# A change to a kernel

A Trainium2 kernel in Tile. Each change is traced through the code before it is run; then its result is given, and at the end why.

## The inputs

From the reference program:

~~~python
D_MODEL = 1024
BATCH = 1
SEQ = 2048
DEPTH = 1
MIX_WIDTH = D_MODEL
ATTN_WIDTH = MIX_WIDTH // 2
SSM_WIDTH = MIX_WIDTH - ATTN_WIDTH
HEAD_DIM = 64
N_Q_HEADS = ATTN_WIDTH // HEAD_DIM
N_KV_HEADS = 2
KV_GROUP = N_Q_HEADS // N_KV_HEADS
WINDOW = 128
BLOCK = 128
ROPE_THETA = 500000.0
ROT_DIM = HEAD_DIM // 4
SSM_GROUP_CH = 16
N_SSM_GROUPS = SSM_WIDTH // SSM_GROUP_CH
SSM_STATE = 64
DT_MIN = 0.001
DT_MAX = 0.1
D_FF = 128 * ((8 * D_MODEL // 3 + 127) // 128)
CONV_WIDTH = 3
NORM_EPS = 1e-5
Q_COLS = N_Q_HEADS * HEAD_DIM
KV_COLS = N_KV_HEADS * HEAD_DIM
IN_COLS = Q_COLS + 2 * KV_COLS + SSM_WIDTH
MASK_VALUE = -1e30
kernel_name = "hybrid_swa_sink_s5_convffn"
_first_inputs = setup_inputs
_narrow_inputs = setup_inputs
~~~

The reference program's inputs, by name, type and shape:

~~~text
x: float32 [1, 2048, 1024]
ln1_g: float32 [1, 1024]
w_in: float32 [1, 1024, 1280]
b_in: float32 [1, 1280]
sinks: float32 [1, 8]
lam_re: float32 [1, 32, 64]
lam_im: float32 [1, 32, 64]
log_step: float32 [1, 32]
ssm_b_re: float32 [1, 32, 64, 16]
ssm_b_im: float32 [1, 32, 64, 16]
ssm_c_re: float32 [1, 32, 16, 64]
ssm_c_im: float32 [1, 32, 16, 64]
ssm_d: float32 [1, 32, 16]
w_glu: float32 [1, 512, 512]
b_glu: float32 [1, 512]
g_attn: float32 [1, 512]
g_ssm: float32 [1, 512]
w_out: float32 [1, 1024, 1024]
ln2_g: float32 [1, 1024]
w_up: float32 [1, 1024, 5632]
conv_w: float32 [1, 3, 5632]
conv_b: float32 [1, 5632]
w_down: float32 [1, 2816, 1024]
lnf_g: float32 [1024]
~~~

## The kernel

This version passes the check below. Parts that the changes do not touch are left out, as marked.

~~~python
from contextlib import ExitStack
import numpy as np
import concourse.bass as bass
import concourse.tile as tile
from concourse import mybir
from concourse._compat import with_exitstack
F32 = mybir.dt.float32
F32R = mybir.dt.float32r
U32 = mybir.dt.uint32
AF = mybir.ActivationFunctionType
ALU = mybir.AluOpType
AX = mybir.AxisListType
P = 128
L = 2048
D = 1024
NB = L // P
KT = D // P
DH = 64
NH = 8
NKV = 2
QC, KC, SW = 512, 128, 512
G, PST, CH = 32, 64, 16
T = 8
NCH = L // T
DF = 2816
NF = DF // P
HT, HF = L // 2, L // 4
EPS = 1e-5
NEG = -1e30
C_IDN, C_MQ, C_MC, C_ONE = 0, 128, 256, 384
C_DM = C_ONE + 2
C_N = C_DM + CH
C_SH = C_N
C_ALL = C_SH + 1024
def constants():
# ... lines 36 to 47 left out
    inv = (500000.0 ** (-np.arange(8) * 2.0 / 16)).astype(np.float32)
    ang = np.arange(L, dtype=np.float32)[:, None] * inv[None]
    cos, sin = np.cos(ang.astype(np.float64)), np.sin(ang.astype(np.float64))
    rope = np.stack([np.concatenate([cos, cos], -1), np.concatenate([-sin, sin], -1)], 1)
    rope = rope.reshape(NB, P, 2, 16).transpose(1, 0, 2, 3)
    return c, np.ascontiguousarray(rope.astype(np.float32))
def f(ap):
    return ap.bitcast(F32)
@with_exitstack
def trunk(ctx, tc, a, out):
    nc = tc.nc
    V, S, Q, E, Y = nc.vector, nc.scalar, nc.gpsimd, nc.tensor, nc.sync
    PS = bass.MemoryType.PSUM
    DR = bass.MemoryType.DRAM
    def pool(stack, name, bufs=1, **kw):
        return stack.enter_context(tc.tile_pool(name=name, bufs=bufs, reuse_waits="tile", **kw))
    cst = pool(ctx, "cst", side="right")
    sm = pool(ctx, "sm", 4, side="right")
    dr = ctx.enter_context(tc.tile_pool(name="dr", bufs=1, space=DR))
    ps = pool(ctx, "ps", 1, space=PS)
    def bank(nm, shape):
        return ps.tile(shape, F32, name=nm, bufs=2 if nm in ("ps", "pz") else 1)
    cc = cst.tile([P, C_N], F32, name="cc")
    idn = cc[:, C_IDN:C_IDN + P]
    ones = cc[:, C_ONE:C_ONE + 2]
    mhalf = cst.tile([P, 4], F32, name="mhalf")
    Q.memset(mhalf, -0.5)
    cw = cst.tile([P, 6 * NF], F32, name="cw")
    cb = cst.tile([P, 2 * NF], F32, name="cb")
    rad = cst.tile([P, 2, G], F32, name="rad")
    GB = 2
    NJ = G // GB
    us_d = dr.tile([G * CH, T, NCH], F32, name="us_d")
    ys_d = dr.tile([G * CH, T, NCH], F32, name="ys_d")
    tb_d = dr.tile([NJ, P, 4, NCH], F32, name="tb_d")
    m_d = dr.tile([NJ, P, 2, 2, GB, P], F32, name="m_d")
    d_d = dr.tile([NJ // 2, P, 2, 2 * GB, P], F32, name="d_d")
    qk_d = dr.tile([NB, P, 24, DH], F32, name="qk_d")
    v_d = dr.tile([NB, P, 4, NKV, DH], F32, name="v_d")
    h_d = dr.tile([NB, P, D], F32, name="h_d")
    h2_d = dr.tile([4, P, KT, HF], F32, name="h2_d")
    act_d = dr.tile([NB // 2, P, NF, 2 * P], F32, name="act_d")
    def bcast(src, n):
        return src.rearrange("(o n) -> o n", o=1).broadcast_to([P, n])
    def ts_(o, i, s1, o0, s2=None, o1=None, eng=None):
        (eng or V).tensor_scalar(out=o, in0=i, scalar1=s1, scalar2=s2, op0=o0, **({} if o1 is None else {"op1": o1}))
    def tt_(o, x, y, op, eng=None):
        (eng or V).tensor_tensor(out=o, in0=x, in1=y, op=op)
    def stt_(o, x, s, y, o0, o1):
        V.scalar_tensor_tensor(out=o, in0=x, scalar=s, in1=y, op0=o0, op1=o1)
    def rstd_of(ss, n):
        s4 = sm.tile([P, 4], F32, name="rs")
        v, y, t, r = (s4[:, i:i + 1] for i in range(4))
        ts_(v, ss, 1.0 / n, ALU.mult, EPS, ALU.add)
        tt_(y, v, mhalf[:, 0:1], ALU.pow, Q)
        stt_(t, y, v, y, ALU.mult, ALU.mult)
        stt_(r, t, -3.0, y, ALU.add, ALU.mult)
        return r
    def split(hi, lo, x, eng=None):
        S.copy(out=hi, in_=x)
        tt_(lo, x, f(hi), ALU.subtract, eng)
    left, right = ExitStack(), ExitStack()
    wp = pool(right, "wp", side="right")
    xa = pool(right, "xa", 2, side="right")
    wus = ExitStack()
    wu = pool(wus, "wu", side="right")
    sp = pool(left, "sp")
    tps = ExitStack()
    tp = pool(tps, "tp")
    ln1 = sp.tile([P, KT], F32, name="ln1")
    b_u = sp.tile([P, 4], F32, name="b_u")
    w_h = {n: pl.tile([P, KT, w], F32R, name=f"w{n}_h") for n, w, pl in (("u", SW, wu), ("q", 768, wp))}
    w_l = {n: pl.tile([P, KT, w], F32R, name=f"w{n}_l") for n, w, pl in (("u", SW, wu), ("q", 768, wp))}
    b_qkv = wp.tile([P, 768], F32, name="b_qkv")
    rope = wp.tile([P, NB, 2, 16], F32, name="rope")
    x_ts = {}
    def load_x(b):
        x_t = xa.tile([P, D], F32, name="x_t")
        Y.dma_start(out=x_t, in_=a["x"][0, b * P:(b + 1) * P, :])
        x_ts[b] = x_t
    raws = [xa.tile([P, SW], F32, name="u_t", bufs=4) for _ in range(4)]
    t = xa.tile([P, 24 * DH], F32, name="qx", bufs=1)
    raws += [t[:, i * SW:(i + 1) * SW] for i in range(3)] + [xa.tile([P, SW], F32, name="vx", bufs=1)]
    def load_w(n, k):
        c0, w = (768, SW) if n == "u" else (0, 768)
        raw = raws.pop(0) if raws else xa.tile([P, w], F32, name="qf")
        Y.dma_start(out=raw, in_=a["w_in"][0, k * P:(k + 1) * P, c0:c0 + w])
        if n == "u" and k in (3, 5, 7):
            S.activation(out=raw, in_=raw, func=AF.Copy, scale=ln1[:, k:k + 1])
            Q.tensor_copy(out=w_h[n][:, k, :], in_=raw)
            tt_(w_l[n][:, k, :], raw, f(w_h[n][:, k, :]), ALU.subtract, Q)
            return
        S.activation(out=w_h[n][:, k, :], in_=raw, func=AF.Copy, scale=ln1[:, k:k + 1])
        stt_(w_l[n][:, k, :], raw, ln1[:, k:k + 1], f(w_h[n][:, k, :]), ALU.mult, ALU.subtract)
    load_x(0)
    Y.dma_start(out=cc, in_=a["consts"][:, 0:C_N])
    Y.dma_start(out=ln1, in_=a["ln1_g"][0].rearrange("(k p) -> p k", p=P))
    S.mul(out=ln1, in_=ln1, mul=-0.5)
    load_w("u", 0)
    load_x(1)
    for k in range(1, KT):
        load_w("u", k)
    Y.dma_start(out=b_u, in_=a["b_in"][0, 768:].rearrange("(k p) -> p k", p=P))
    u_t = None
    def norm_in(g):
        hi = xa.tile([P, KT, 2 * P], F32R, name="hnT_hi")
        lo = xa.tile([P, KT, 2 * P], F32R, name="hnT_lo")
        for b in (2 * g, 2 * g + 1):
            if b not in x_ts:
                load_x(b)
            x_t = x_ts.pop(b)
            hn = xa.tile([P, D], F32, name="hn", bufs=1)
            ss = sm.tile([P, 1], F32, name="ss")
            dump = hn if g else tp.tile([P, D], F32, name="cn")
            S.activation(out=dump, in_=x_t, func=AF.Square, accum_out=ss)
            r = rstd_of(ss, D)
            ts_(hn, x_t, r, ALU.mult)
            for hf in range(2):
                pt = bank(("pp", "px", "po", "ps")[(b * 2 + hf) % 4] if g == 0 else "pp", [P, 4, P])
                for j in range(4):
                    k = hf * 4 + j
                    E.transpose(out=pt[:, j, :], in_=hn[:, k * P:(k + 1) * P], identity=idn)
                ks = slice(hf * 4, hf * 4 + 4)
                ts = slice((b % 2) * P, (b % 2 + 1) * P)
                split(hi[:, ks, ts], lo[:, ks, ts], pt)
        return hi, lo
    def proj_u(g, hi, lo):
        nonlocal u_t
        for j in range(4):
            pu = bank("pz", [P, 2 * P])
            cs = slice(j * P, (j + 1) * P)
            n = 0
            for k in range(KT):
                for l, r in ((w_h, hi), (w_h, lo), (w_l, hi)):
                    E.matmul(out=pu, lhsT=l["u"][:, k, cs], rhs=r[:, k, :], start=n == 0, stop=n == 3 * KT - 1)
                    n += 1
            if g % 2 == 0 and j == 0:
                u_t = [xa.tile([P, T, 64], F32, name="u_t", bufs=4) for _ in range(4)]
            S.activation(out=u_t[j][:, :, (g % 2) * 32:(g % 2 + 1) * 32].rearrange("p t k -> p k t"),
                         in_=pu.rearrange("p (k t) -> p k t", t=T), func=AF.Identity, bias=b_u[:, j:j + 1])
            if g % 2 == 1:
                c0 = (g // 2) * 64
                Y.dma_start(out=us_d[j * P:(j + 1) * P, :, c0:c0 + 64], in_=u_t[j])
    vlast = {}
    def proj_qkv(b, hi, lo):
        en = V if b >= NB - 2 else Q
        ts = slice((b % 2) * P, (b % 2 + 1) * P)
        pq = bank("pi", [P, 512])
        pkv = bank("ps", [P, 256])
        n = 0
        for k in range(KT):
            for l, r in ((hi, w_h), (hi, w_l), (lo, w_h)):
                st, sp_ = n == 0, n == 3 * KT - 1
                E.matmul(out=pq, lhsT=l[:, k, ts], rhs=r["q"][:, k, 0:512], start=st, stop=sp_)
                E.matmul(out=pkv, lhsT=l[:, k, ts], rhs=r["q"][:, k, 512:768], start=st, stop=sp_)
                n += 1
        qf = xa.tile([P, 768], F32, name="qf")
        stt_(qf[:, 0:QC], pq, 0.125, b_qkv[:, 0:QC], ALU.mult, ALU.add)
        tt_(qf[:, QC:768], pkv, b_qkv[:, QC:768], ALU.add)
        x = qf[:, 0:640].rearrange("p (h d) -> p h d", d=DH)
        ra = xa.tile([P, 10, 16], F32, name="ra", bufs=1)
        rb = xa.tile([P, 10, 16], F32, name="rb", bufs=1)
        rc, rs = (rope[:, b, i, :].rearrange("p (o d) -> p o d", o=1).broadcast_to([P, 10, 16]) for i in range(2))
        tt_(ra, x[:, :, 0:16], rc, ALU.mult, en)
        tt_(rb[:, :, 0:8], x[:, :, 8:16], rs[:, :, 0:8], ALU.mult, en)
        tt_(rb[:, :, 8:16], x[:, :, 0:8], rs[:, :, 8:16], ALU.mult, en)
        tt_(x[:, :, 0:16], ra, rb, ALU.add, en)
        qx = xa.tile([P, 24, DH], F32R, name="qx", bufs=1)
        q2 = qx[:, 0:16].rearrange("p (h x) d -> p h x d", x=2)
        k4 = qx[:, 16:].rearrange("p (v x y) d -> p v x y d", x=2, y=2)
        split(q2[:, :, 0], q2[:, :, 1], x[:, 0:8])
        for y in range(2):
            split(k4[:, :, 0, y], k4[:, :, 1, y], x[:, 8:10], en)
        Y.dma_start(out=qk_d[b], in_=f(qx))
        v = qf[:, 640:768].rearrange("p (h d) -> p h d", d=DH)
        vx = xa.tile([P, 4, NKV, DH], F32R, name="vx", bufs=1)
        split(vx[:, 0], vx[:, 1], v, en)
        n = 2
        if b - 1 in vlast:
            dv = xa.tile([P, NKV, DH], F32, name="dv", bufs=1)
            tt_(dv, v, vlast.pop(b - 1), ALU.subtract, en)
            split(vx[:, 2], vx[:, 3], dv, en)
            n = 4
        Y.dma_start(out=v_d[b, :, 0:n], in_=f(vx[:, 0:n]))
        vlast[b] = v
    hnT = {}
    def pass_a(g):
        hnT[g] = norm_in(g)
        if 0 < g < NB // 2 - 1:
            both_qkv(g - 1)
        proj_u(g, *hnT[g])
    def both_qkv(g):
        for b in (2 * g, 2 * g + 1):
            proj_qkv(b, *hnT[g])
    aux = cst.tile([P, 20], F32, name="aux")
    sink, nsink, g_a = aux[:, 0:NH], aux[:, NH:2 * NH], aux[:, 16:20]
    snk = wp.tile([P, NH], F32, name="snk")
    Y.dma_start(out=snk, in_=bcast(a["sinks"][0], NH))
    Y.dma_start(out=g_a, in_=a["g_attn"][0].rearrange("(k p) -> p k", p=P))
    s5 = snk.rearrange("p (v i r) -> p v i r", v=NKV, r=2)
    for r in range(2):
        V.tensor_copy(out=sink.rearrange("p (v r i) -> p v r i", v=NKV, r=2)[:, :, r, :], in_=s5[:, :, :, r])
    ts_(nsink, sink, -1.0, ALU.mult)
    ts_(g_a, g_a, -0.5, ALU.mult)
    pass_a(0)
    for k in range(KT):
        load_w("q", k)
    Y.dma_start(out=b_qkv, in_=bcast(a["b_in"][0, 0:768], 768))
    Y.dma_start(out=rope, in_=a["rope"])
    ts_(b_qkv[:, 0:QC], b_qkv[:, 0:QC], 0.125, ALU.mult)
    pass_a(1)
    H0, H1 = slice(0, PST), slice(PST, P)
    shm = sp.tile([P, T, P], F32R, name="shm")
    for h in range(2):
        shf = tp.tile([P, T // 2, P], F32, name="shf")
        Y.dma_start(out=shf, in_=a["consts"][:, C_SH + h * 512:C_SH + (h + 1) * 512].rearrange("p (t m) -> p t m", m=P))
        S.copy(out=shm[:, h * 4:h * 4 + 4], in_=shf)
    lt = tp.tile([G, 2, 2, PST], F32, name="lt")
    for i, nm in enumerate(("lam_re", "lam_im")):
        for d in range(2):
            Y.dma_start(out=lt[:, i, d], in_=a[nm][0])
    dt = tp.tile([P, G], F32, name="dt")
    Y.dma_start(out=dt, in_=bcast(a["log_step"][0], G))
    bre = tp.tile([P, G, CH], F32, name="bre")
    bim = tp.tile([P, G, CH], F32, name="bim")
    for t_, nm in ((bre, "ssm_b_re"), (bim, "ssm_b_im")):
        for hs in (H0, H1):
            Y.dma_start(out=t_[hs], in_=a[nm][0].rearrange("g p c -> p g c"))
    cn = tp.tile([P, 4, 2, 2, PST], F32, name="cn")
    for i, nm in enumerate(("ssm_c_re", "ssm_c_im")):
        for d in range(2):
            Y.dma_start(out=cn[:, :, i, d, :],
                        in_=a[nm][0].rearrange("g c p -> (g c) p").rearrange("(j r) p -> r j p", r=P))
    dsk = sp.tile([P, G, CH], F32, name="dsk")
    Y.dma_start(out=dsk, in_=bcast(a["ssm_d"][0].rearrange("g c -> (g c)"), G * CH))
    m2 = cc[:, C_DM:C_DM + CH].rearrange("p (o c) -> p o c", o=1).broadcast_to([P, G, CH])
    tt_(dsk, dsk, m2, ALU.mult, Q)
    cr = tp.tile([6 * NF // 2, 3, P], F32, name="cr")
    Y.dma_start(out=cr[:, 0:2], in_=a["conv_w"][0].rearrange("t (s p) -> (t s) p", p=P).rearrange("(s r) p -> r s p", s=2))
    Y.dma_start(out=cr[0:2 * NF, 2], in_=a["conv_b"][0].rearrange("(f p) -> f p", p=P))
# ... lines 288 to 296 left out
    lam = tp.tile([P, 2, G], F32, name="lam")
    V.tensor_copy(out=lam, in_=pl)
    cT = sp.tile([P, 2, G * CH], F32, name="cT")
# ... lines 300 to 304 left out
    cS = sp.tile([P, G * CH], F32, name="cS")
# ... lines 306 to 308 left out
    ang = tp.tile([P, 2, G], F32, name="ang")
# ... lines 310 to 314 left out
    def tmp(n):
        return tp.tile([P, 2, G], F32, name="tr_" + n)
    MAGIC = 12582912.0
    nq, fl, red, z2, sn, cs_, od = (tmp(n) for n in ("nq", "fl", "red", "z2", "sn", "cs", "od"))
    ts_(nq, ang, float(2 / np.pi), ALU.mult, MAGIC, ALU.add)
    ts_(nq, nq, MAGIC, ALU.subtract)
    stt_(red, nq, -1.5703125, ang, ALU.mult, ALU.add)
    stt_(red, nq, -4.837512969970703125e-4, red, ALU.mult, ALU.add)
    stt_(red, nq, -7.54978995489188216e-8, red, ALU.mult, ALU.add)
    ts_(fl, nq, 0.25, ALU.mult, -0.375, ALU.add)
    ts_(fl, fl, MAGIC, ALU.add)
    ts_(fl, fl, MAGIC, ALU.subtract)
    stt_(nq, fl, -4.0, nq, ALU.mult, ALU.add)
    tt_(z2, red, red, ALU.mult)
# ... lines 329 to 357 left out
    pw = tp.tile([P, 2, G, T + 1], F32, name="pw")
# ... lines 359 to 362 left out
    pt1 = tp.tile([P, G, 4], F32, name="pt1")
    def cmul(ore, oim, xre, xim, yre, yim, t1, eng=None):
        tt_(ore, xre, yre, ALU.mult, eng)
        tt_(t1, xim, yim, ALU.mult, eng)
        tt_(ore, ore, t1, ALU.subtract, eng)
        tt_(oim, xre, yim, ALU.mult, eng)
        tt_(t1, xim, yre, ALU.mult, eng)
        tt_(oim, oim, t1, ALU.add, eng)
# ... lines 371 to 378 left out
    V.tensor_copy(out=xm[:, 1], in_=pw[:, 1, :, 1])
    tt_(den, lam, lam, ALU.mult)
    tt_(den[:, 0], den[:, 0], den[:, 1], ALU.add)
    V.reciprocal(out=den[:, 0], in_=den[:, 0])
# ... lines 383 to 387 left out
    tt_(den[:, 1], xm[:, 0], lam[:, 1], ALU.mult)
    tt_(fc[:, 1], fc[:, 1], den[:, 1], ALU.subtract)
    tt_(fc[:, 1], fc[:, 1], den[:, 0], ALU.mult)
    bb = sp.tile([P, 2, G, CH], F32, name="bb")
    bt = tp.tile([P, G, CH], F32, name="bt")
    fb = [fc[:, i].rearrange("p (g o) -> p g o", o=1).broadcast_to([P, G, CH]) for i in range(2)]
    cmul(bb[:, 0], bb[:, 1], bre, bim, fb[0], fb[1], bt, eng=Q)
    p1, p2, q1, q2 = (sp.tile([P, G, T], F32, name=n) for n in ("p1", "p2", "q1", "q2"))
# ... lines 396 to 405 left out
    ph = tp.tile([P, 8, 2, G], F32, name="ph")
    V.tensor_copy(out=ph[:, 0, 0], in_=cos_[:, 1])
    V.tensor_copy(out=ph[:, 0, 1], in_=sin_[:, 1])
    for j in range(7):
        sq2 = tmp("sin")
        tt_(sq2, ph[:, j], ph[:, j], ALU.mult)
        stt_(ph[:, j + 1, 1], ph[:, j, 0], 2.0, ph[:, j, 1], ALU.mult, ALU.mult)
        tt_(ph[:, j + 1, 0], sq2[:, 0], sq2[:, 1], ALU.subtract)
    NP = G // 2
    php = sp.tile([P, 8, 2, NP], F32, name="php")
    for i, hs in enumerate((H0, H1)):
        S.copy(out=php[hs].rearrange("p i x g -> p (i x) g"),
               in_=ph[hs].rearrange("p i x (g r) -> p (i x) g r", r=2)[:, :, :, i])
    nsn = sp.tile([P, 3, NP], F32, name="nsn")
    S.mul(out=nsn, in_=php[:, 5:8, 1], mul=-1.0)
    NT0 = 32
    tb0 = sp.tile([P, 2, NP, NT0], F32, name="tb0")
    tb1 = tp.tile([P, NP, NT0 // 2], F32, name="tb1")
# ... lines 424 to 432 left out
    def bc(x):
        return x.rearrange("p g (c o) -> p g c o", o=1).broadcast_to(sh4)
    def bt_(x):
        return x.rearrange("p g (o t) -> p g o t", o=1).broadcast_to(sh4)
    def tables(j):
        tb = mt.tile([P, 3, NCH], F32, name="tb", bufs=2)
        t2 = mt.tile([P, 2, NCH // 2], F32, name="tt2", bufs=2)
        S.copy(out=tb[:, 0:2, 0:NT0], in_=tb0[:, :, j, :])
        for i in range(5, 8):
            n = 1 << i
            lo, hi = slice(0, n), slice(n, 2 * n)
            c_, s_ = (php[:, i, x, j:j + 1] for x in range(2))
            S.mul(out=t2[:, 0, lo], in_=tb[:, 1, lo], mul=nsn[:, i - 5, j:j + 1])
            S.mul(out=t2[:, 1, lo], in_=tb[:, 0, lo], mul=s_)
            stt_(tb[:, 0:2, hi], tb[:, 0:2, lo], c_, t2[:, :, lo], ALU.mult, ALU.add)
        S.mul(out=tb[:, 2], in_=tb[:, 1], mul=-1.0)
        Y.dma_start(out=tb_d[j, :, 0:2], in_=tb[:, 0:2])
        Y.dma_start(out=tb_d[j, :, 2:4], in_=tb[:, 0:3:2])
    kt = None
    def matrices(j):
        nonlocal kt
        gs = slice(j * GB, (j + 1) * GB)
        fs = slice(j * GB * CH, (j + 1) * GB * CH)
        w = mt.tile(sh4, F32, name="w")
        nn = mt.tile(sh4, F32, name="nn")
        b0, b1 = bc(bb[:, 0, gs]), bc(bb[:, 1, gs])
        c0, c1 = (bc(cT[:, i, fs].rearrange("p (g c) -> p g c", c=CH)) for i in range(2))
        for o, x0, x1, y0, y1, eng in ((w, b0, b1, p1, p2, None), (nn, c0, c1, q1, q2, Q)):
            t4 = mt.tile(sh4, F32, name="t4" if eng is None else "t4q")
            tt_(o, x0, bt_(y0[:, gs]), ALU.mult, eng)
            tt_(t4, x1, bt_(y1[:, gs]), ALU.mult, eng)
            tt_(o, o, t4, ALU.add, eng)
        m_ = mt.tile([P, 2, 2, GB, P], F32R, name="m_", bufs=2)
        pt = bank("px", [P, GB, P])
        for i in range(GB):
            E.transpose(out=pt[:, i, :], in_=w[:, i].rearrange("p c t -> p (c t)"), identity=idn)
        split(m_[:, 0, 0], m_[:, 0, 1], pt)
        split(m_[:, 1, 0], m_[:, 1, 1], nn.rearrange("p g c t -> p g (c t)"), Q)
        pk = bank("po", [P, GB, CH])
        for i in range(GB):
            gi = j * GB + i
            E.matmul(out=pk[:, i, :], lhsT=w[:, i].rearrange("p c t -> p (c t)"), rhs=cS[:, gi * CH:(gi + 1) * CH],
                     start=True, stop=True)
        if j % 2 == 0:
            kt = mt.tile([P, 2, GB * CH], F32, name="kt", bufs=2)
        tt_(kt[:, j % 2], pk.rearrange("p g c -> p (g c)"), dsk[:, gs].rearrange("p g c -> p (g c)"), ALU.add)
        Y.dma_start(out=m_d[j], in_=f(m_))
        if j % 2 == 0:
            return
        dm = mt.tile([P, 2, 2 * GB, P], F32R, name="dm")
        kx = mt.tile([P, 2, 2 * GB * CH], F32R, name="kx", bufs=2)
        split(kx[:, 0], kx[:, 1], kt.rearrange("p j c -> p (j c)"))
        for h in range(2):
            pd = bank(("px", "po")[h], [P, 4, 2, 2 * GB * CH])
            for t in range(4):
                E.matmul(out=pd[:, t], lhsT=shm[:, h * 4 + t], rhs=kx, start=True, stop=True)
            S.copy(out=dm.rearrange("p x g (c t) -> p t x (g c)", t=T)[:, h * 4:h * 4 + 4], in_=pd)
        Y.dma_start(out=d_d[j // 2], in_=f(dm))
    j = 0
    for g in range(2, NB // 2 - 2):
        pass_a(g)
        while j < NJ and j < (g - 1) * 5:
            tables(j)
            matrices(j)
            j += 1
    pass_a(NB // 2 - 2)
    while j < NJ:
        tables(j)
        matrices(j)
        j += 1
    left.close()
    sst = ExitStack()
    H0, H1 = slice(0, PST), slice(PST, P)
    N1 = NCH - 1
    given = {}
    def load_m(j):
        ct = s2.tile([P, GB, 2, NCH], F32, name="ct")
        m_ = s2.tile([P, 4, 2, GB, P], F32R, name="ms")
        Y.dma_start(out=f(m_[:, 0:2]), in_=m_d[j])
        Y.dma_start(out=f(m_[:, 2]), in_=d_d[j // 2, :, :, j % 2 * GB:(j % 2 + 1) * GB])
        tb = tb_d[j].rearrange("(i p) x k -> p i x k", i=GB)
        Y.dma_start(out=ct[H0], in_=tb[:, :, 0:2])
        Y.dma_start(out=ct[H1], in_=tb[:, :, 2:4])
        Y.dma_start(out=f(m_[H0, 3]), in_=m_d[j, H1, 1])
        Y.dma_start(out=f(m_[H1, 3]), in_=m_d[j, H0, 1])
        given[j] = [ct, m_]
    def load_u(j):
        u = s2.tile([P, GB, NCH], F32, name="u")
        Y.dma_start(out=u, in_=us_d[j * GB * CH:(j + 1) * GB * CH].rearrange("(g c) t k -> (c t) g k", c=CH))
        given[j].append(u)
    def load_ssm(j):
        load_m(j)
        load_u(j)
    def ssm(j):
        fs = slice(j * GB * CH, (j + 1) * GB * CH)
        ct, m_, u = given.pop(j)
        uh = s2.tile([P, GB, NCH], F32R, name="uh")
        ul = s2.tile([P, GB, NCH], F32R, name="ul")
        split(uh, ul, u, V)
        for i in range(GB):
            gi = j * GB + i
            pv = bank("pz", [P, NCH])
            for n, (l, r) in enumerate(((0, uh), (0, ul), (1, uh))):
                E.matmul(out=pv, lhsT=m_[:, 0, l, i], rhs=r[:, i], start=n == 0, stop=n == 2)
            vv = s2.tile([P, 2, NCH], F32, name="vv")
            v1, v2 = vv[:, 0], vv[:, 1]
            tt_(v1[:, 0:N1], pv[:, 0:N1], ct[:, i, 0, 1:], ALU.mult)
            for ha, hb in ((H0, H1), (H1, H0)):
                tt_(v2[ha, 0:N1], pv[hb, 0:N1], ct[ha, i, 1, 1:], ALU.mult)
            tt_(v1[:, 0:N1], v1[:, 0:N1], v2[:, 0:N1], ALU.add, Q)
            z = zb[gi % 2]
            V.tensor_tensor_scan(out=z[:, 1:], data0=rad[:, 1, gi:gi + 1].broadcast_to([P, N1]), data1=v1[:, 0:N1],
                                 initial=0.0, op0=ALU.mult, op1=ALU.add)
            zh = s2.tile([P, 2, NCH], F32R, name="zh")
            zl = s2.tile([P, 2, NCH], F32R, name="zl")
            zz = z.rearrange("p (o k) -> p o k", o=1).broadcast_to([P, 2, NCH])
            tt_(vv, zz, ct[:, i], ALU.mult, V if j < 2 else Q)
            split(zh, zl, vv)
            py = bank("pz", [P, NCH])
            n = 0
            for mt_, rh, rl in ((2, uh[:, i], ul[:, i]), (1, zh[:, 0], zl[:, 0]), (3, zh[:, 1], zl[:, 1])):
                for l, r in ((0, rh), (0, rl), (1, rh)):
                    E.matmul(out=py, lhsT=m_[:, mt_, l, i], rhs=r, start=n == 0, stop=n == 8)
                    n += 1
            S.copy(out=u[:, i], in_=py)
        Y.dma_start(out=ys_d[fs].rearrange("(g c) t k -> (c t) g k", c=CH), in_=u)
    pass_a(NB // 2 - 1)
    wus.close()
    gws = ExitStack()
    gy = pool(ctx, "gy", 2)
    s2 = pool(sst, "s2", 2)
    idrs = [s2.tile([P, P], F32R, name="idr", bufs=1)]
    S.copy(out=idrs[0], in_=idn)
    zb = [s2.tile([P, NCH], F32, name=f"zb{i}", bufs=1) for i in range(2)]
    for z in zb:
        Q.memset(z[:, 0:1], 0.0)
    for j in range(2):
        load_ssm(j)
    qkvs, keys, vals, turned = {}, {}, {}, {}
    def load_qkv(b):
        q = gy.tile([P, 16, DH], F32R, name="yt")
        k = gy.tile([P, 8, DH], F32R, name="yh")
        Y.dma_start(out=f(q), in_=qk_d[b, :, 0:16])
        Y.dma_start(out=f(k), in_=qk_d[b, :, 16:])
        qkvs[b] = q, k
    for b in range(2):
        load_qkv(b)
    def kb_(x, w):
        return x.rearrange("p (o k) -> p o k", o=1).broadcast_to([P, w, P])
    def load_v(b, vs, ds):
        Y.dma_start(out=f(vs[:, 1::2]), in_=v_d[b, :, 0:2].rearrange("p x v d -> p (x v) d"))
        if ds is not None:
            Y.dma_start(out=f(ds[:, 1::2]), in_=v_d[b, :, 2:4].rearrange("p x v d -> p (x v) d"))
        vals[b] = vs, ds
    def padded(t, x, kv, r):
        n = 2 * (x * NKV + kv) + 1 - r
        return t[:, n:n + 2].rearrange("p x d -> p (x d)")
    def attention(b):
        qt, kk = turned.pop(b)
        vs, ds = vals[b]
        early = b == 0
        k0 = P if b == 0 else 0
        po = bank("po", [P, 4, P])
        for kv in range(NKV):
            if early:
                s = xa.tile([P, 4, P], F32, name="u_t", bufs=4)
# ... lines 599 to 611 left out
            m = sm.tile([P, 4], F32, name="m")
            den = sm.tile([P, 4], F32, name="den")
            if early:
                e = sm.tile([P, 4], F32, name="e")
# ... lines 616 to 620 left out
            else:
                s = s[:, kv]
                V.tensor_reduce(out=m, in_=s, axis=AX.X, op=ALU.max, negate=True)
                w = ap_.tile([P, 4, P + 1], F32, name="w")
# ... lines 625 to 638 left out
            if early:
                t2 = xa.tile([P, 2, 4, P], F32R, name="hn", bufs=1)
                th, tl = t2[:, 0], t2[:, 1]
            else:
                th = ap_.tile([P, 4, P], F32R, name="th")
                tl = ap_.tile([P, 4, P], F32R, name="tl")
            split(th, tl, pt)
            if b == 0:
                terms = [(vs, 0, th), (vs, 1, th), (vs, 0, tl)]
            else:
                mh = ap_.tile([P, 4, P], F32R, name="mh")
                ml = ap_.tile([P, 4, P], F32R, name="ml")
                for o, i in ((mh, th), (ml, tl)):
                    Q.affine_select(out=o, in_=i, compare_op=ALU.is_ge, fill=0.0, base=0,
                                    pattern=[[0, 4], [1, P]], channel_multiplier=-1)
                vp = vals[b - 1][0]
                terms = [(vp, 0, th), (vp, 1, th), (vp, 0, tl), (ds, 0, mh), (ds, 1, mh), (ds, 0, ml)]
            for n, (l, x, w) in enumerate(terms):
                for r in range(2):
                    E.matmul(out=po[:, kv * 2:kv * 2 + 2, :], lhsT=padded(l, x, kv, r), rhs=w[:, r * 2:r * 2 + 2, :],
                             start=n + r == 0, stop=n + r == len(terms))
        return po
    def attention_end(po):
        th = oa.tile([P, 4, P], F32R, name="ath")
        tl = oa.tile([P, 4, P], F32R, name="atl")
        split(th, tl, po)
        return th, tl, sumsq(po)
    def attention_in(b):
        (q, k), idr = qkvs.pop(b), idrs[0]
        qt = gy.tile([P, 8, P], F32R, name="yl")
        for h in range(2):
            pt = bank("px", [P, 4, P])
            for j in range(4):
                n = (h * 4 + j) * 2
                E.transpose(out=pt[:, j, :].bitcast(F32R), in_=q[:, n:n + 2].rearrange("p x d -> p (x d)"), identity=idr)
            S.copy(out=qt[:, 4 * h:4 * h + 4], in_=pt)
        kk = keys.pop(b, None) or gy.tile([P, NKV, 2, 2 * P], F32R, name="sm_")
        pt = bank("px", [P, NKV, 2, P])
        for kv in range(NKV):
            for x in range(2):
                n = kv * 4 + x * 2
                E.transpose(out=pt[:, kv, x, :].bitcast(F32R), in_=k[:, n:n + 2].rearrange("p x d -> p (x d)"), identity=idr)
        S.copy(out=kk[:, :, :, P:], in_=pt)
        if b < NB - 1:
            keys[b + 1] = gy.tile([P, NKV, 2, 2 * P], F32R, name="sm_")
            V.tensor_copy(out=keys[b + 1][:, :, :, 0:P], in_=kk[:, :, :, P:])
        turned[b] = qt, kk
    v0 = xa.tile([P, 2 * NKV * 2 + 1, DH], F32R, name="x_t")
    Q.memset(f(v0[:, 0::2]), 0.0)
    load_v(0, v0, None)
    for b in range(NB - 4, NB):
        proj_qkv(b, *hnT[b // 2])
        if b == NB - 4:
            ssm(0)
            load_ssm(2)
        elif b == NB - 2:
            attention_in(0)
            po0 = attention(0)
    right.close()
    oa = pool(ctx, "oa", 2, side="right")
    pbs, pcs = ExitStack(), ExitStack()
    ap_ = pool(pcs, "ap_", 2, side="right")
    wo = pool(pbs, "wo", side="right")
    vpad = [ap_.tile([P, 2 * NKV * 2 + 1, DH], F32R, name=f"vpad{i}", bufs=1) for i in range(5)]
    for t in vpad:
        Q.memset(f(t[:, 0::2]), 0.0)
    def next_v(b):
        load_v(b, vpad[b % 3], vpad[3 + b % 2] if b > 0 else None)
    slots = [ap_.tile([P, NKV, 4, P + 1], F32, name=f"s{i}", bufs=1) for i in range(2)]
    for t in slots:
        Q.tensor_copy(out=t[:, :, :, P], in_=sink.rearrange("p (v h) -> p v h", v=NKV))
    idrs[0] = ap_.tile([P, P], F32R, name="idr", bufs=1)
    S.copy(out=idrs[0], in_=idn)
    w_oh = wo.tile([P, 4, D], F32R, name="w_oh")
    w_ol = wo.tile([P, 4, D], F32R, name="w_ol")
    def out_half(th, tl, wh, wl, done, nms=("pi", "pi")):
        for c in range(2):
            po = bank(nms[c], [P, 512])
            cs = slice(c * 512, (c + 1) * 512)
            n = 0
            for k in range(4):
                for l, r in ((th, wh), (th, wl), (tl, wh)):
                    E.matmul(out=po, lhsT=l[:, k, :], rhs=r[k][:, cs], start=n == 0, stop=n == 11)
                    n += 1
            done(po, cs)
    def xh(shape=None):
        return oa.tile(shape or [P, D], F32, name="xh")
    def xt(shape=None):
        return oa.tile(shape or [P, D], F32, name="xt", bufs=1)
    def sumsq(t, scale=1.0):
        sq = oa.tile([P, 4, P], F32, name="sq")
        S.activation(out=sq, in_=t, func=AF.Square, scale=scale)
        tt_(sq[:, 0:2], sq[:, 0:2], sq[:, 2:4], ALU.add, Q)
        return sq
    def rstd_by_token(sq, nm):
        pn = bank(nm, [P, 2])
        for i in range(2):
            E.matmul(out=pn, lhsT=sq[:, i, :], rhs=ones, start=i == 0, stop=i == 1)
        return rstd_of(pn[:, 0:1], 512)
    def load_wo(k):
        raw = xh()
        Y.dma_start(out=raw, in_=a["w_out"][0, k * P:(k + 1) * P, :])
        S.activation(out=raw, in_=raw, func=AF.Copy, scale=g_a[:, k:k + 1])
        split(w_oh[:, k, :], w_ol[:, k, :], raw, Q)
    def attn_out(b, th, tl, sq):
        x_t = xh()
        Y.dma_start(out=x_t, in_=a["x"][0, b * P:(b + 1) * P, :])
        r = rstd_by_token(sq, "pi")
        out_half(th, tl, [w_oh[:, k] for k in range(4)], [w_ol[:, k] for k in range(4)],
                 lambda po, cs: stt_(x_t[:, cs], po, r, x_t[:, cs], ALU.mult, ALU.add))
        Y.dma_start(out=h_d[b], in_=x_t)
    def w4(nm, shape=None):
        return [gw.tile(shape or [P, D], F32R, name=nm + x, bufs=3) for x in "hl"]
    def load_gate():
        g_s = gw.tile([P, 4], F32, name="g_s")
        bg = gw.tile([P, 4], F32, name="bg")
        Y.dma_start(out=g_s, in_=a["g_ssm"][0].rearrange("(k p) -> p k", p=P))
        Y.dma_start(out=bg, in_=a["b_glu"][0].rearrange("(k p) -> p k", p=P))
# ... lines 757 to 759 left out
        for k in range(4):
            if k % 2 == 0:
                t4 = w4("uw", [P, 2, SW])
            raw = xt() if k % 2 else oa.tile([P, D], F32, name="ln", bufs=1)
            Y.dma_start(out=raw[:, 0:SW], in_=a["w_glu"][0, k * P:(k + 1) * P, :])
            split(t4[0][:, k % 2], t4[1][:, k % 2], raw[:, 0:SW], Q)
            for x in range(2):
                wg[x].append(t4[x][:, k % 2])
        for k in range(4):
            raw = xt() if k % 2 else oa.tile([P, D], F32, name="ln", bufs=1)
            Y.dma_start(out=raw, in_=a["w_out"][0, 512 + k * P:512 + (k + 1) * P, :])
            for x, t in zip((wsh, wsl), w4("dw" if k < 3 else "uw")):
                x.append(t)
            ts_(wsh[k], raw, g_s[:, k:k + 1], ALU.mult)
            stt_(wsl[k], raw, g_s[:, k:k + 1], f(wsh[k]), ALU.mult, ALU.subtract)
        return wg, wsh, wsl, bg
    NQ = L // 256
    ygs, hns = {}, {}
    yts = {}
    def d_load(q):
        k0 = q * 256 // T
        yts[q] = gy.tile([P, 4, T, 32], F32, name="yt")
        for j in range(4):
            Y.dma_start(out=yts[q][:, j], in_=ys_d[j * P:(j + 1) * P, :, k0:k0 + 32])
    def d_gelu(q):
        yt = yts.pop(q)
        yg = yt.rearrange("p j t k -> p j (t k)")
        S.activation(out=yg, in_=yg, func=AF.Gelu_apprx_tanh)
        yh = gy.tile([P, 4, 256], F32R, name="yh")
        yl = gy.tile([P, 4, 256], F32R, name="yh")
        split(yh, yl, yg)
        ygs[q] = yg, yh, yl
    def d_gate(q):
        yg, yh, yl = ygs[q]
        sm_ = gy.tile([P, 4, 32, T], F32, name="sm_")
        for o in range(4):
            pg = bank("pz", [P, 256])
            n = 0
            for k in range(4):
                for l, r in ((wg[0], yh), (wg[0], yl), (wg[1], yh)):
                    E.matmul(out=pg, lhsT=l[k][:, o * P:(o + 1) * P], rhs=r[:, k], start=n == 0, stop=n == 11)
                    n += 1
            S.activation(out=pg, in_=pg, func=AF.Tanh, bias=bg[:, o:o + 1], scale=0.5)
            stt_(sm_[:, o].rearrange("p k t -> p t k"), pg.rearrange("p (t k) -> p t k", t=T), 1.0,
                 yg[:, o].rearrange("p (t k) -> p t k", t=T), ALU.add, ALU.mult)
        ygs[q] = sm_.rearrange("p o k t -> p o (k t)")
    for b in range(2):
        next_v(b)
    ssm(1)
    load_ssm(3)
    for k in range(4):
        load_wo(k)
    j = J0 = 2
    SB = 14
    ats = {0: attention_end(po0)}
    for b in range(NB):
        if b + 2 < NB:
            load_qkv(b + 2)
        if b == SB:
            sst.close()
            gw = pool(gws, "gw")
            wg, wsh, wsl, bg = load_gate()
        if b > 0:
            attention_in(b)
        if b == NB - 1:
            for q in range(2):
                d_load(q)
            d_gelu(0)
            d_gate(0)
            d_gelu(1)
            d_load(2)
        if b not in ats:
            ats[b] = attention_end(attention(b))
        if b + 2 < NB:
            next_v(b + 2)
        while j < NJ and (j - J0) * SB < (b + 1) * (NJ - J0):
            ssm(j)
            if j + 2 < NJ:
                load_ssm(j + 2)
            j += 1
        if b > 0:
            attn_out(b - 1, *ats.pop(b - 1))
    attn_out(NB - 1, *ats.pop(NB - 1))
    pbs.close()
    pcs.close()
    acc = pool(ctx, "acc", side="right")
    ln2 = oa.tile([P, D], F32, name="ln", bufs=1)
    Y.dma_start(out=ln2, in_=bcast(a["ln2_g"][0], D))
    S.mul(out=ln2, in_=ln2, mul=-0.5)
    def d_out(q, t):
        b = q * 2 + t
        s3 = ygs[q][:, :, t * P:(t + 1) * P]
        sh = oa.tile([P, 4, P], F32R, name="ath")
        sl = oa.tile([P, 4, P], F32R, name="atl")
        split(sh, sl, s3)
        ht = gy.tile([P, D], F32, name="yl")
        Y.dma_start(out=ht, in_=h_d[b])
        r = rstd_by_token(sumsq(s3, 0.5), "ps")
        out_half(sh, sl, wsh, wsl, lambda po, cs: stt_(ht[:, cs], po, r, ht[:, cs], ALU.mult, ALU.add), ("pi", "po"))
        Y.dma_start(out=h_d[b], in_=ht)
        hn = xh() if t else acc.tile([P, D], F32, name="sums", bufs=2)
        ss = sm.tile([P, 1], F32, name="ss")
# ... lines 862 to 865 left out
    def d_turn(b):
        hn = hns.pop(b)
        h2f = xt([P, KT, P])
        for hf in range(2):
            pt = bank("px" if hf else "pp", [P, 4, P])
            for j in range(4):
                k = hf * 4 + j
                E.transpose(out=pt[:, j, :], in_=hn[:, k * P:(k + 1) * P], identity=idn)
            S.copy(out=h2f[:, hf * 4:hf * 4 + 4], in_=pt)
        Y.dma_start(out=h2_d[b // 4, :, :, (b % 4) * P:(b % 4 + 1) * P], in_=h2f)
    NP = 7
# ... lines 877 to 880 left out
    def stage(nm):
        return acc.tile([P, 4, HF], F32, name=nm)
    def fixed(load, kh, les="VQVQVQQ"):
        def blk(nm, i, j):
            t = stage(nm)[:, 0:kh]
            load(t, i, j)
            return t
        def op(n, t):
            pl = acc if n < 4 else ef
            hi, lo = (pl.tile([P, 4, HF], F32R, name=f"r{n}{x}")[:, 0:kh] for x in "hl")
            eng = {"V": V, "Q": Q}[les[n]]
            for k0 in range(0, kh, 2):
                ks = slice(k0, min(k0 + 2, kh))
                split(hi[:, ks], lo[:, ks], t[:, ks], eng)
            return hi, lo
        p, q = blk("sg0", 0, 0), blk("sg1", 0, 1)
        yield None
        yield op(0, p)
        tt_(q, q, p, ALU.subtract)
        yield op(1, q)
        p = blk("sg0", 1, 1)
        tt_(p, p, q, ALU.subtract)
        yield op(2, p)
        q = blk("sg1", 0, 0)
        tt_(q, p, q, ALU.subtract)
        yield op(3, q)
        q = blk("sg1", 1, 0)
        yield op(4, q)
        tt_(p, q, p, ALU.subtract)
        q = blk("sg1", 1, 1)
        yield op(5, q)
        yield op(6, p)
    slot = [0, 0]
    def halves(kh):
        nm = ("sq", "ath", "atl", "xt", "ln")[slot[0] % 5]
        slot[0] += 1
        if nm in ("xt", "ln"):
            t = oa.tile([P, 2, 4, P], F32R, name=nm, bufs=1)
            return t[:, 0, 0:kh], t[:, 1, 0:kh]
        return [oa.tile([P, 4, P], F32R, name=nm)[:, 0:kh] for _ in range(2)]
    def raw4(shape):
        slot[1] += 1
        return gy.tile(shape, F32, name=("yh", "yt")[slot[1] % 2])
    def moving(a11, a12, a21, a22):
        kh = a11.shape[1]
        x = acc.tile([P, 2, 4, P], F32, name="sums", bufs=2)
        s3, s2_ = x[:, 0, 0:kh], x[:, 1, 0:kh]
        def op(t):
            hi, lo = halves(kh)
            split(hi, lo, t, Q)
            return hi, lo
        yield op(a11)
        tt_(s3, a11, a21, ALU.subtract)
        tt_(a21, a21, a22, ALU.add)
        yield op(a21)
        tt_(s2_, a21, a11, ALU.subtract)
        yield op(s2_)
        yield op(s3)
        yield op(a12)
        tt_(s2_, a12, s2_, ALU.subtract)
        yield op(s2_)
        yield op(a22)
    turn = [0, 0]
    def mm_bank(n):
        k = int(n == 1)
        turn[k] += 1
        return bank((("ps", "pz"), ("pi", "po"))[k or n == 5][turn[k] % 2], [P, HF])
    def pair(ops, res, cs, nxt=None, more=None):
        m5 = {}
        for n in range(NP):
            hi, lo = res[n]
            kh = hi.shape[1]
            for s_, o in enumerate(ops):
                ah, al = next(o)
                b = mm_bank(n)
                m = 0
                for k in range(kh):
                    for l, r in ((ah, hi), (ah, lo), (al, hi)):
                        E.matmul(out=b, lhsT=l[:, k], rhs=r[:, k], start=m == 0, stop=m == 3 * kh - 1)
                        m += 1
                c = cs[s_]
                if n == 0:
                    S.copy(out=c[0], in_=b)
                elif n == 1:
                    m5[s_] = b
                else:
                    o, i = ((1, 0), (2, 1), (0, 0), (1, 1), (2, 2))[n - 2]
                    tt_(c[o], b, c[i], ALU.add)
                if n == 3:
                    tt_(c[3], m5[s_], c[2], ALU.add)
                    tt_(c[1], m5.pop(s_), c[1], ALU.add)
                if more is not None and n in (2, 3):
                    more[s_](n)
            if nxt is not None:
                nxt.append(next(nxt[0]))
    def up_load(fx):
        given_up[fx] = []
        for fc_ in (fx, NF + fx):
            raw = raw4([P, KT, P])
            mark[0] = Y.dma_start(out=raw, in_=w_up[:, :, fc_ * P:(fc_ + 1) * P])
            given_up[fx].append(raw)
    def h2_load(hb):
        return lambda t, i, j: Y.dma_start(out=t, in_=h2_d[hb * 2 + j, :, i * 4:i * 4 + 4, :])
    b0 = fixed(h2_load(0), 4, "VVVVVVV")
    res = []
    for q in range(NQ):
# ... lines 987 to 1001 left out
        if q == NQ // 2 + 1:
            next(b0)
            for _ in range(4):
                res.append(next(b0))
    for b in (NB - 2, NB - 1):
        d_turn(b)
    gws.close()
    ef = pool(ctx, "ef")
    carry = cc[:, C_MQ:C_MQ + 4 * NF].rearrange("p (f i t) -> p f i t", i=2, t=2)
    def up_step(fx):
        if fx not in given_up:
            up_load(fx)
        yield from moving(*(t[:, i:i + 4] for t in given_up.pop(fx) for i in (0, 4)))
    def up_place(hb, fx):
        u = [gy.tile([P, HT + 2], F32, name=nm) for nm in ("yl", "sm_")]
        for i in range(2):
            if hb == 0:
                Q.memset(u[i][:, 0:2], 0.0)
            else:
                Q.tensor_copy(out=u[i][:, 0:2], in_=carry[:, fx, i])
        return u, [u[i][:, 2 + j * HF:2 + (j + 1) * HF] for i in range(2) for j in range(2)]
    def up_end(hb, fx, u):
# ... lines 1024 to 1026 left out
        act = oa.tile([P, HT], F32, name="xh")
# ... lines 1028 to 1041 left out
        Y.dma_start(out=act_d[hb * 4:hb * 4 + 4, :, fx, :].rearrange("q p t -> p q t"),
                    in_=act.rearrange("p (q t) -> p q t", t=2 * P))
    KG = [(0, 4), (8, 4), (16, 3)]
    def dn_load(f0, kh):
        return lambda t, i, j: Y.dma_start(
            out=t, in_=a["w_down"][0, (f0 + i * kh) * P:(f0 + (i + 1) * kh) * P, j * HF:(j + 1) * HF].rearrange("(k p) c -> p k c", p=P))
    builds = [b0, fixed(h2_load(1), 4)] + [fixed(dn_load(*g), g[1]) for g in KG]
    while len(res) < NP:
        res.append(next(b0))
    def pass_of(n, pairs):
        nonlocal res
        nx = builds[n + 1] if n + 1 < len(builds) else None
        for i, (steps, end) in enumerate(pairs):
            nxt = [nx] if nx and i == len(pairs) - 1 else None
            ops, cs = steps()
            pair(ops, res, cs[0], nxt, *cs[2:])
            if i == len(pairs) - 3 and nx:
                with tc.issue_after(mark[0].ins):
                    next(nx)
# ... lines 1061 to 1063 left out
    for hb in range(2):
        def up_pair(fx):
            def steps():
                ps_ = [up_place(hb, fx + i) for i in range(2)]
                return [up_step(fx + i) for i in range(2)], ([c for _, c in ps_], [u for u, _ in ps_])
            def end(us):
                for i, u in enumerate(us):
                    up_end(hb, fx + i, u)
            return steps, end
        pass_of(hb, [up_pair(fx) for fx in range(0, NF, 2)])
    lnf = None
    def dn_step(q, f0, kh):
        t = []
        for i in range(2):
            raw = raw4([P, 4, 2 * P])
            mark[0] = Y.dma_start(out=raw[:, 0:kh], in_=act_d[q, :, f0 + i * kh:f0 + (i + 1) * kh, :])
            t.append([raw[:, 0:kh, j * P:(j + 1) * P] for j in range(2)])
        yield from moving(t[0][0], t[1][0], t[0][1], t[1][1])
    def dn_place(q, last):
        h = [gy.tile([P, HT + 2], F32, name=nm)[:, 0:D] for nm in ("yl", "sm_")]
        c = [h[i][:, j * HF:(j + 1) * HF] for i in range(2) for j in range(2)]
        h0 = [oa.tile([P, D], F32, name="xh") for _ in range(2)]
        for i in range(2):
            Y.dma_start(out=h0[i], in_=h_d[2 * q + i])
        def more(n):
            for i in (0,) if n == 2 else (1, 2, 3):
                tt_(c[i], c[i], h0[i // 2][:, (i % 2) * HF:(i % 2 + 1) * HF], ALU.add, V if last else (V, Q)[i % 2])
        return h, c, more
    def dn_end(q, h, last):
# ... lines 1093 to 1096 left out
        for t in range(2):
            ss = sm.tile([P, 2], F32, name="ss2")
            dump = acc.tile([P, 4, HF], F32, name=f"sg{t}")
# ... lines 1100 to 1108 left out
    for g, (f0, kh) in enumerate(KG):
        if g == len(KG) - 1:
            lnf = acc.tile([P, D], F32, name="lnf")
            Y.dma_start(out=lnf, in_=bcast(a["lnf_g"], D))
            S.mul(out=lnf, in_=lnf, mul=-0.5)
        def dn_pair(q, w):
            def steps():
                last = q == NB // 2 - 1 and g == len(KG) - 1
                ps_ = [dn_place(q + i, last) for i in range(w)]
                hs, cs, more = zip(*ps_)
                return [dn_step(q + i, f0, kh) for i in range(w)], (cs, hs, more)
            def end(hs):
                for i, h in enumerate(hs):
                    dn_end(q + i, h, g == len(KG) - 1)
            return steps, end
        cut = [(q, 2) for q in range(0, NB // 2, 2)]
        if g == len(KG) - 1:
            q, _ = cut.pop()
            cut += [(q, 1), (q + 1, 1)]
        pass_of(2 + g, [dn_pair(*c) for c in cut])
_INS = ["x", "ln1_g", "w_in", "b_in", "sinks", "lam_re", "lam_im", "log_step", "ssm_b_re", "ssm_b_im",
        "ssm_c_re", "ssm_c_im", "ssm_d", "w_glu", "b_glu", "g_attn", "g_ssm", "w_out", "ln2_g",
        "w_up", "conv_w", "conv_b", "w_down", "lnf_g"]
def kernel(**inputs):
# ... lines 1133 to 1139 left out
    for n, v in given.items():
        arrays[f"in_{n}_dram"] = v
        aps[n] = nc.dram_tensor(f"in_{n}_dram", v.shape, mybir.dt.from_np(v.dtype), kind="ExternalInput").ap()
    o = nc.dram_tensor("out_0_dram", (1, L, D), F32, kind="ExternalOutput").ap()
# ... lines 1144 to 1148 left out
~~~

## The check

Each version is built for the chip and then run in the instruction-level simulator with its race detector on. The run must end, and the outputs must be finite and agree with the reference within bounds. A version can fail by a data race, a semaphore race, a deadlock, NaN or inf, wrong values, a read of memory that it has not written, or a refusal by the build. The simulator fills memory that was never written with NaN and refuses most reads of bytes that still belong to an earlier tile. Tile gives a tile its slot at its first write; tiles of one tag take their slots in the order in which the code first writes them, while other ready work may be reordered; a deadlock over slots is found when the kernel is built.

## Change 1, to the kernel above

~~~diff
--- before.py
+++ after.py
@@ -85,6 +85,7 @@
     qk_d = dr.tile([NB, P, 24, DH], F32, name="qk_d")
     v_d = dr.tile([NB, P, 4, NKV, DH], F32, name="v_d")
     h_d = dr.tile([NB, P, D], F32, name="h_d")
+    hn_d = dr.tile([2, 2, P, KT, 2 * P], F32, name="hn_d")
     h2_d = dr.tile([4, P, KT, HF], F32, name="h2_d")
     act_d = dr.tile([NB // 2, P, NF, 2 * P], F32, name="act_d")
     def bcast(src, n):
@@ -127,7 +128,7 @@
         x_ts[b] = x_t
     raws = [xa.tile([P, SW], F32, name="u_t", bufs=4) for _ in range(4)]
     t = xa.tile([P, 24 * DH], F32, name="qx", bufs=1)
-    raws += [t[:, i * SW:(i + 1) * SW] for i in range(3)] + [xa.tile([P, SW], F32, name="vx", bufs=1)]
+    raws += [t[:, i * SW:(i + 1) * SW] for i in range(3)] + []
     def load_w(n, k):
         c0, w = (768, SW) if n == "u" else (0, 768)
         raw = raws.pop(0) if raws else xa.tile([P, w], F32, name="qf")
@@ -190,7 +191,7 @@
                 Y.dma_start(out=us_d[j * P:(j + 1) * P, :, c0:c0 + 64], in_=u_t[j])
     vlast = {}
     def proj_qkv(b, hi, lo):
-        en = V if b >= NB - 2 else Q
+        en = Q
         ts = slice((b % 2) * P, (b % 2 + 1) * P)
         pq = bank("pi", [P, 512])
         pkv = bank("ps", [P, 256])
@@ -220,22 +221,35 @@
             split(k4[:, :, 0, y], k4[:, :, 1, y], x[:, 8:10], en)
         Y.dma_start(out=qk_d[b], in_=f(qx))
         v = qf[:, 640:768].rearrange("p (h d) -> p h d", d=DH)
-        vx = xa.tile([P, 4, NKV, DH], F32R, name="vx", bufs=1)
+        vx = xa.tile([P, 2, NKV, DH], F32R, name="vx", bufs=1)
         split(vx[:, 0], vx[:, 1], v, en)
-        n = 2
-        if b - 1 in vlast:
-            dv = xa.tile([P, NKV, DH], F32, name="dv", bufs=1)
-            tt_(dv, v, vlast.pop(b - 1), ALU.subtract, en)
-            split(vx[:, 2], vx[:, 3], dv, en)
-            n = 4
-        Y.dma_start(out=v_d[b, :, 0:n], in_=f(vx[:, 0:n]))
+        Y.dma_start(out=v_d[b, :, 0:2], in_=f(vx[:, 0:2]))
+        if b in (2 * LATE[0] - 1, 2 * LATE[-1] + 2):
+            keep = xa.tile([P, NKV, DH], F32, name="vk" if b < 2 * LATE[0] else "u_t", bufs=1 if b < 2 * LATE[0] else 4)
+            Q.tensor_copy(out=keep, in_=v)
+            v = keep
         vlast[b] = v
+        for c in (b, b + 1):
+            if c - 1 in vlast and c in vlast:
+                dv = xa.tile([P, NKV, DH], F32, name="dv", bufs=1)
+                dx = xa.tile([P, 2, NKV, DH], F32R, name="dx", bufs=1)
+                tt_(dv, vlast[c], vlast[c - 1], ALU.subtract, en)
+                split(dx[:, 0], dx[:, 1], dv, en)
+                Y.dma_start(out=v_d[c, :, 2:4], in_=f(dx))
     hnT = {}
+    LATE = (4, 5)
+    def hn_back(g):
+        hnT[g] = [xa.tile([P, KT, 2 * P], F32R, name="hnT_" + x) for x in ("hi", "lo")]
+        for i, t in enumerate(hnT[g]):
+            Y.dma_start(out=f(t), in_=hn_d[g - LATE[0], i])
     def pass_a(g):
         hnT[g] = norm_in(g)
-        if 0 < g < NB // 2 - 1:
+        if 0 < g <= LATE[0]:
             both_qkv(g - 1)
         proj_u(g, *hnT[g])
+        if g in LATE:
+            for i, t in enumerate(hnT.pop(g)):
+                Y.dma_start(out=hn_d[g - LATE[0], i], in_=f(t))
     def both_qkv(g):
         for b in (2 * g, 2 * g + 1):
             proj_qkv(b, *hnT[g])
@@ -491,7 +505,7 @@
     j = 0
     for g in range(2, NB // 2 - 2):
         pass_a(g)
-        while j < NJ and j < (g - 1) * 5:
+        while j < NJ and j < (g - 1) * 4:
             tables(j)
             matrices(j)
             j += 1
@@ -686,14 +700,19 @@
     v0 = xa.tile([P, 2 * NKV * 2 + 1, DH], F32R, name="x_t")
     Q.memset(f(v0[:, 0::2]), 0.0)
     load_v(0, v0, None)
-    for b in range(NB - 4, NB):
-        proj_qkv(b, *hnT[b // 2])
-        if b == NB - 4:
-            ssm(0)
-            load_ssm(2)
-        elif b == NB - 2:
-            attention_in(0)
-            po0 = attention(0)
+    J0 = 6
+    for i, g in enumerate((6, 7) + LATE):
+        for b in (2 * g, 2 * g + 1):
+            proj_qkv(b, *hnT[g])
+            if b == NB - 1:
+                for c in LATE:
+                    hn_back(c)
+            j = 2 * i + b % 2 - 1
+            if 0 <= j < J0:
+                ssm(j)
+                load_ssm(j + 2)
+    attention_in(0)
+    po0 = attention(0)
     right.close()
     oa = pool(ctx, "oa", 2, side="right")
     pbs, pcs = ExitStack(), ExitStack()
@@ -805,11 +824,9 @@
         ygs[q] = sm_.rearrange("p o k t -> p o (k t)")
     for b in range(2):
         next_v(b)
-    ssm(1)
-    load_ssm(3)
     for k in range(4):
         load_wo(k)
-    j = J0 = 2
+    j = J0
     SB = 14
     ats = {0: attention_end(po0)}
     for b in range(NB):
~~~

### Trace

**Step 1. Hunks in order.**
- `hn_d` is a new DRAM tile `[2, 2, P, KT, 2 * P]`.
- `raws` loses its `vx` entry, so 7 buffers serve 8 `load_w("u", k)` calls.
- `en` is always `Q`; it was `V` for b = 14, 15.
- `vx` halves to 1 KiB. New tags are `dx` and `vk`, and a `keep` tile may take tag `u_t`. The difference write is now a loop over c = b, b+1.
- `LATE = (4, 5)`: `pass_a` spills hnT[4] and hnT[5] to `hn_d`; `hn_back` reloads them.
- The `matrices` rate goes from 5 to 4 per pass.
- The tail loop runs g = 6, 7, 4, 5 with `ssm(0..5)` inside. `attention(0)` moves after it, and `J0` is 6.

**Step 2. Weight staging.** Does the eighth load find a buffer? k = 0..3 pop `u_t`, k = 4..6 pop slices of `t`, and k = 7 takes `xa.tile([P, w], F32, name="qf")` with w = 512. The tag has 2 slots, sized to 768 columns by later tiles. The Q copy and subtraction at k = 7 read SBUF only. `load_w("q", 0..7)` then rotates the same two slots, each freed by its consumers. No reader of the old `vx` staging remains.

**Step 3. Which blocks run when.** `if 0 < g <= LATE[0]` gives qkv(0..3) at g = 1..4, so b = 0..7. At g = 5, 6, 7 nothing is projected. The tail gives b = 12, 13, 14, 15, 8, 9, 10, 11. All sixteen blocks occur once, so every `qk_d[b]` and `v_d[b, :, 0:2]` is written before the main loop loads it. `load_qkv(0)` and `load_qkv(1)` before the tail, and `load_v(0, v0, None)`, need only blocks 0 and 1, done in the passes.

**Step 4. Rotation of hnT, two slots per tag.** At g = 4, `norm_in(4)` writes one slot while `both_qkv(3)` reads hnT[3] in the other; then `proj_u(4)` and the store of hnT[4]. hnT[5] takes slot 3, whose last reader is qkv(3). hnT[6] takes slot 4, after `proj_u(4)` and the store. hnT[7] takes slot 5 likewise. In the tail, `hn_back` follows `proj_qkv(15, ...)`: hnT[4] replaces 6 and hnT[5] replaces 7, both fully read by code already emitted. The popped entries are recreated under the same keys before g = 4 is projected.

Could the reload wait on something behind it on the sync queue? It waits for matmuls of blocks 12 to 15, whose inputs are resident, and for stores issued earlier. Nothing it needs comes after it, so there is no cycle. The DRAM read-after-write is a tracked tile dependency: Tile places its wait on the store's completion, which matters because the Trainium skill says two DMAs on one queue are not ordered in their data. Indices `g - LATE[0]` are 0 and 1, and i is 0 or 1, matching shape `[P, KT, 256]`.

**Step 5. The V differences.** Can `vlast` hold a recycled `qf` slot?
- b = 0: c = 0 lacks −1 and c = 1 lacks 1; nothing.
- b = 1: c = 1 reads qf of 0 and 1, the two live slots.
- b = 7: `keep` in `vk`; c = 7 reads qf(6) and `vk`.
- b = 12: `keep` in `u_t`; 11 and 13 are absent.
- b = 13: c = 13 reads qf(13) and `u_t`. b = 14 and b = 15 read the two current qf slots.
- b = 8: c = 8 reads qf(8) and `vk`; 9 is absent.
- b = 9 and b = 10 read adjacent slots.
- b = 11: c = 11 reads qf(11) and qf(10); c = 12 reads the kept 12 and qf(11).

Every c from 1 to 15 is produced exactly once, as later minus earlier. No stale `vlast` entry (for instance 15 or 6) meets a new neighbour. `load_v` with `ds` for b > 0 therefore finds columns 2:4 written. `v_d[0, :, 2:4]` stays unwritten, but `ds` is None there.

**Step 6. Slot waits on keep, dv, dx.** `u_t` has 4 slots. After `proj_u(7)`'s stores, `keep` takes one at b = 12, and no `u_t` tile is opened in the tail until `attention(0)`, after c = 12 has read it. `dv` and `dx` have one slot each. At b = 11 only c = 11 and c = 12 run back to back, and the second waits for the first's store. `vk` is opened once. Nothing waits on a later instruction.

**Step 7. Engines.** With `en = Q`, operands are parts of `x`, `rope`, `ra`, `rb`, `qx`, `v`, `vx`, `dv`, `dx` and the kept tiles, all SBUF. The PSUM reads `stt_(qf...)` and `tt_(qf[:, QC:768], pkv, ...)` keep the vector engine, so the skill's ban on GpSimd touching PSUM is respected. `Q.tensor_copy(out=keep, in_=v)` is SBUF to SBUF. Q-to-Q dependencies get semaphores from Tile.

**Step 8. SSM order.** j = 2i + b%2 − 1 runs −1, 0, 1, 2, 3, 4, 5, 6; six calls remain, `ssm(0..5)`, each followed by `load_ssm(j + 2)`. Initially 0 and 1 are loaded, so `given` holds 6 and 7 at the end, and the main loop starts at `j = J0` = 6. At b = 13, (j − 6)·14 < 140 drains up to j = 15, before `sst.close()` at b = 14. `matrices` now reaches 4, 8, 12, 16 for g = 2..5; all odd j complete their `d_d` pair.

**Step 9. PSUM.** `ssm` uses `pz`, projections use `pi` and `ps`, `attention_in` uses `px`, and `po0` uses `po`. Between `attention(0)` and `attention_end(po0)` only `load_wo` and V loads run, and they use no bank.

**Step 10. Space, tail phase, bytes.** cst about 2752; sm about 768 from six printed tags; wp 54304. xa: 8192 + 8192 + 6144 + 1024 + 512 + 1024 + 512 + 6144 + 32768 + 4096 + 1280 = 69888. gy: 8192 + 8192 + 8256 + 8256 = 32896. s2: 49152 + 512 + 2048 = 51712. The sum is 212320 against about 208 KiB. The growth is 512: `vk` 512 and `dx` 1024, less `vx` 1024.

The earlier phase holds `wu` (32768) in place of gy and s2, plus sp near 25856 and mt near 26112. That sums to about 212448, which also fits. mt's opening lies in omitted lines, so a few hundred bytes of doubt remain.

**Step 11. Correction to step 6.** Attention's omitted lines may open further `u_t` tiles. They still follow the last read of `keep`, so the closure stands.

**Step 12. Weighing.** The riskiest new access is the c = 12 difference, reading a tile kept across seven other blocks; `name="vk" if b < 2 * LATE[0] else "u_t"` closes it by giving each kept block its own slot. The reload of hnT is closed by its place after `proj_qkv(15)`. The remaining risk is the narrow SBUF margin, which the printed tiles leave positive. The forecast is that the version passes.

Verdict before the run: it passes the check (chance of passing: 82 in 100).

### Result

The version passed the check. It also gave the right result on a Trainium2 chip.

## Why change 1 passed

A near version produced NaN or inf:

~~~text
NonfiniteError: v_d_78 has 32768 nan elements, 100%
~~~

From that version to this one:

~~~diff
--- before.py
+++ after.py
@@ -234,5 +234,5 @@
                 dv = xa.tile([P, NKV, DH], F32, name="dv", bufs=1)
                 dx = xa.tile([P, 2, NKV, DH], F32R, name="dx", bufs=1)
-                tt_(dv, vlast[c], vlast.pop(c - 1), ALU.subtract, en)
+                tt_(dv, vlast[c], vlast[c - 1], ALU.subtract, en)
                 split(dx[:, 0], dx[:, 1], dv, en)
                 Y.dma_start(out=v_d[c, :, 2:4], in_=f(dx))
~~~

The fragile place is block 12's difference. The tail projects 12, 13, 14, 15, 8, 9, 10, 11, so `vlast[12]` is needed twice: at b = 13 as predecessor (c = 13) and at b = 11 as successor (c = 12). `tt_(dv, vlast[c], vlast[c - 1], ALU.subtract, en)` leaves the entry in place, and `keep` holds its bytes in a `u_t` slot while the two `qf` slots rotate.

The near version wrote `vlast.pop(c - 1)`. At b = 13 that removed entry 12. At b = 11 the test `c - 1 in vlast and c in vlast` then failed for c = 12, and `v_d[12, :, 2:4]` was never written. Every other c still found both entries.

The message fits: "v_d_78 has 32768 nan elements, 100%", and one block's `2:4` slice is 128 · 2 · 2 · 64 = 32768 elements. The reader is not named; likely it is `load_v(12, ...)`, which reads `v_d[b, :, 2:4]`.

The kernel before the change also popped, but ran blocks in ascending order, so each entry served at most once, as predecessor of the next block. The rule comes from the check's statement that never-written memory is NaN, plus the code's order.

The trace in hindsight. The forecast was right. Step 5 decided it: it follows block 12 to both uses, b = 13 and b = 11, and finds c = 1 to 15 each written once.

Step 9 is false in "only `load_wo` and V loads run": `Q.memset(f(t[:, 0::2]), 0.0)`, the `Q.tensor_copy` into `slots` and `S.copy(out=idrs[0], in_=idn)` also stand there. None uses a bank, so its conclusion holds.

Step 12 credits the slot name alone; the lookup without `pop` is needed too.

Step 10's sums recount to 212320 and 212448, but `mt` uses `sh4`, set in left-out lines. The pass settles that the space fits, and that attention's hidden `u_t` use does no harm in the check.

To carry over. When a change reorders blocks whose results are paired with neighbours, list every use of each kept entry in the new order. Behind a membership test, a lookup that removes the entry at its first use silently skips the second write.
